# A change to a kernel

A Trainium2 kernel in raw Bass. Each change is traced through the code before it is run; then its result is given, and at the end why.

## The inputs

From the reference program:

~~~python
D_MODEL = 1024
BATCH = 1
SEQ = 1024
DEPTH = 2
GRID_W = 64
CTX_LEN = 256
N_MIXERS = 2
N_HYENA = (DEPTH + 1) // 2
N_MLA = DEPTH // 2
ALPHA = (2.0 * DEPTH) ** 0.25
BETA = (8.0 * DEPTH) ** -0.25
LN_EPS = 1e-6
RMS_EPS = 1e-6
HY_ORDER = 2
HY_EMB = 33
HY_FILT_W = 64
HY_TARGET = 1e-2
HY_FAST = 0.3
HY_SLOW = 1.5
MLA_HEADS = 8
Q_LORA = 384
KV_LORA = 256
QK_NOPE = 128
QK_ROPE = 64
V_DIM = 128
ROPE_BASE = 10000.0
ATTN_SCALE = (QK_NOPE + QK_ROPE) ** -0.5
Q_BLOCK = 128
D_FF = -(-8 * D_MODEL // (3 * 256)) * 256
kernel_name = "hybrid_hyena_mla_dit_block"
~~~

The reference program's inputs, by name, type and shape:

~~~text
x: float32 [1, 1024, 1024]
c: float32 [1, 1024]
ctx: float32 [1, 256, 1024]
c_ctx: float32 [1024]
mod_w: float32 [2, 1024, 6144]
mod_b: float32 [2, 6144]
ln_g: float32 [2, 2, 1024]
ln_b: float32 [2, 2, 1024]
hy_w_in: float32 [1, 1024, 3072]
hy_b_in: float32 [1, 3072]
hy_conv_w: float32 [1, 3, 3072]
hy_conv_b: float32 [1, 3072]
hy_fw1: float32 [1, 33, 64]
hy_fb1: float32 [1, 64]
hy_fw2: float32 [1, 64, 64]
hy_fb2: float32 [1, 64]
hy_fw3: float32 [1, 64, 4096]
hy_freq: float32 [1, 2, 64]
hy_fbias: float32 [1, 2, 1024]
hy_w_out: float32 [1, 1024, 1024]
hy_b_out: float32 [1, 1024]
mla_wdq: float32 [1, 1024, 384]
mla_gq: float32 [1, 384]
mla_wuq: float32 [1, 384, 1536]
mla_wdkv: float32 [1, 1024, 256]
mla_gkv: float32 [1, 256]
mla_wkr: float32 [1, 1024, 64]
mla_wuk: float32 [1, 256, 1024]
mla_wuv: float32 [1, 256, 1024]
mla_wo: float32 [1, 1024, 1024]
ffn_wg: float32 [2, 1024, 2816]
ffn_wu: float32 [2, 1024, 2816]
ffn_wd: float32 [2, 2816, 1024]
~~~

## The kernel

This version passes the check below. Parts that the changes do not touch are left out, as marked.

~~~python
from contextlib import ExitStack
import math
import numpy as np
import concourse.bass as bass
from concourse import mybir
F32 = mybir.dt.float32
F32R = mybir.dt.float32r
ACT = mybir.ActivationFunctionType
ALU = mybir.AluOpType
AX_X = mybir.AxisListType.X
P = 128
D = 1024
KD = D // P
L_X = 1024
L_C = 256
# ... lines 16 to 23 left out
CW = 256
NCH = D // CW
# ... lines 26 to 43 left out
def dft_constants(L):
    N = 2 * L
    NB = N // P
    S = 64 // NB
# ... lines 48 to 61 left out
    n2 = np.arange(NB)
# ... lines 63 to 94 left out
    for slot in range(2 * slots):
        for i in range(NB):
            c, rest = divmod(i, NB // 2)
            quarter, v = divmod(rest, 2)
# ... lines 99 to 111 left out
def filter_constants(L):
    N = 2 * L
    NB = N // P
# ... lines 115 to 122 left out
    nt = -t[m, 0].T
# ... lines 124 to 165 left out
def build(nc, a, out):
    NBX, NBC = 2 * L_X // P, 2 * L_C // P
# ... lines 168 to 170 left out
    NIT = NCH + 1
    STEPS = [("K", 0, q) for q in range(4)] + [("Z", 0, 0), ("S", 0, 0)]
    for it in range(NIT):
# ... lines 174 to 189 left out
    with ctx:
        def sem(name):
            return ctx.enter_context(nc.semaphore(name))
        def sb(stack, name, shape, dt=F32):
            return stack.enter_context(nc.sbuf_tensor(name, shape, dt))
# ... lines 195 to 209 left out
        with ExitStack() as s:
            Hs0 = sb(s, "Hs0", [P, KD, 2, T_ALL], F32R)
            with ExitStack() as s2:
                h2 = sb(s2, "h2", [P, NBX + NBC, 64])
# ... lines 214 to 289 left out
        with ExitStack() as s:
            s1 = [sb(s, f"s1_{i}", [P, 1024]) for i in range(2)]
            ksb = [sb(s, "ksb0", [P, 512])]
            dec = [sb(s, f"dec{i}", [P, CW]) for i in range(2)]
            t2k = sb(s, "t2k", [P, 8192])
            ksb += [sb(s, f"ksb{i}", [P, 512]) for i in (1, 2, 3)]
            kk = sb(s, "kk", [P, 4096])
            s1 += [sb(s, f"s1_{i}", [P, 1024]) for i in (2, 3)]
            w1 = [sb(s, f"w1_{i}", [P, 512]) for i in range(4)]
# ... lines 299 to 305 stand in the diff
            zbuf = sb(s, "zbuf", [P, 2048])
            ident = sb(s, "ident", [P, P])
            f1i = sb(s, "f1i", [P, 2, 64])
            sb(s, "fu_end", [P, 256])
# ... lines 310 to 316 stand in the diff
            sb(s, "xr_end", [P, 168])
            t2w = sb(s, "t2w", [P, 4096])
            gbuf = sb(s, "gbuf", [P, 2048])
            prod = [sb(s, f"prod{i}", [P, 2, 512]) for i in range(2)]
# ... lines 321 to 323 left out
        ps = ctx.enter_context(nc.psum_tensor("ps", [P, 8, 512], F32))
# ... lines 325 to 328 left out
        def mod(layer, which, k, c):
# ... lines 330 to 364 left out
        class Wino:
# ... lines 366 to 368 left out
            wsum, done = sem("wino_weight_summed"), sem("wino_product_done")
# ... lines 370 to 387 left out
            def at(self, U):
# ... lines 389 to 431 left out
        s_sw, s_jl = s_wr[0:4], s_wr[4:6]
# ... lines 433 to 451 left out
        s_zl, s_gl = sem("v_loaded"), sem("gate_loaded")
        s_af, s_ae = sem("bankA_full"), sem("bankA_emptied")
        s_bf, s_be = sem("bankB_full"), sem("bankB_emptied")
        s_dec, s_km = sem("decay_ready"), sem("filter_decayed")
# ... lines 456 to 461 stand in the diff
        s_zc = sem("context_z_moved")
        s_x2, s_x2a = sem("x_reloaded"), sem("residual_prepared")
        s_ml = sem("mla_constants_loaded")
        s_msq, s_mms = sem("latent_squared"), sem("latent_square_summed")
# ... lines 466 to 490 left out
        def bank(i, n=512):
            return ps[:, i, 0:n]
        def pair(i):
            return ps[:, i:i + 2, :]
        def rows64(i):
            return slice(64 * i, 64 * i + 64)
# ... lines 497 to 540 left out
        def stream_pe(pe, sm, tiles, X, T, before=None, per_k=None):
# ... lines 542 to 586 left out
        def mean(pe, L, S, b):
            pe.wait_ge(s_sum, L.sums)
            pe.matmul(bank(b, L.n_), ones[:], S[:, L.cols], start=True, stop=True).then_inc(L.mu, 1)
# ... lines 590 to 605 left out
        def deviation(act, L, b):
# ... lines 607 to 609 left out
            act.activation(L.rstd[:, 0:L.n_], bank(b, L.n_), ACT.Sqrt, bias=eps_t[:]).then_inc(L.std, 1)
# ... lines 611 to 613 left out
        def normed(dve, L):
            dve.wait_ge(L.rs, L.ci + 1)
            dve.wait_ge(L.sq, 4 * L.ci + 4)
            for h in L.order:
                r = R[:, 2 * h:2 * h + 2, L.cols]
                dve.tensor_tensor(r, r, L.rstd[:, 0:L.n_].unsqueeze(1).to_broadcast([P, 2, L.n_]), ALU.mult).then_inc(L.n, 1)
# ... lines 620 to 633 left out
        def first_half_residual(dve, L, ks):
            for k in ks:
                dve.wait_ge(L.n, L.normed_at(k // 2))
                dve.tensor_scalar(rst[:, k, :], R[:, k, L.cols], der[:, L.idx, 4, k:k + 1], der[:, L.idx, 5, k:k + 1],
                                  ALU.mult, ALU.add).then_inc(L.r, 1)
# ... lines 639 to 683 left out
        def add_out(dve, r, o, gate, emptied):
            dve.scalar_tensor_tensor(out=r, in0=o, scalar=gate, in1=r, op0=ALU.mult, op1=ALU.add).then_inc(emptied, 1)
# ... lines 686 to 689 left out
        def residual_prepare(act, t):
# ... lines 691 to 695 left out
            for c, (t0, n) in enumerate(((0, L_X), (L_X, L_C))):
                r = R[:, k, t0:t0 + n]
                act.activation(r, r, ACT.Identity, scale=ALPHA, bias=gb0[:, c, k:k + 1]).then_inc(s_x2a, 1)
# ... lines 699 to 738 left out
        def mix_x_low(dve, l, c, ks):
            for k in ks:
                dve.wait_ge(s_yhi, mix_x_at(l, c, k))
                dve.tensor_tensor(mix_lo[c][:, k, :], mix_x_raw(l, c, k), mix_hi[c][:, k, :].bitcast(F32), ALU.subtract
                                  ).then_inc(s_ylo, 1)
# ... lines 744 to 788 left out
        def mixer_out_act(act, l):
            L0, Lc = norms[2 * l, 0], norms[0, 2]
            for t in range(KD):
                if t + 3 < KD:
                    m = MIX_FIRST[l][t + 3]
                    if l == 0 and m in (4, 5):
                        act.wait_ge(s_af, A_END["B", NCH, 1])
# ... lines 796 to 980 left out
        def gu_act(act, w):
# ... lines 982 to 985 left out
            for U in range(w.units):
# ... lines 987 to 1017 left out
                if U + 3 < w.units:
                    ahead = w.at(U + 3)
# ... lines 1020 to 1032 left out
        def gu_dve(dve, w):
# ... lines 1034 to 1064 left out
            for U in range(w.units):
# ... lines 1066 to 1078 left out
                if U + 3 < w.units:
                    ahead = w.at(U + 3)
# ... lines 1081 to 1128 left out
        def down_high(act, w, v):
            i, kt = v // NP, v % NP
            if v == 0:
                act.wait_ge(w.done, w.DONE + w.unit(NP - 1, 2, 1) + 1)
            if v >= 3:
                unit_done(act, w, v - 3)
            if v == 3:
                act.wait_ge(w.done, w.DONE + w.units)
# ... lines 1137 to 1181 left out
        def down_dve(dve, w, count):
            dve.wait_ge(w.done, w.DONE + w.units)
# ... lines 1184 to 1199 left out
        def down_pe(pe, w):
            L = norms[2 * w.l + 1, 0]
            for v in range(7 * NP):
# ... lines 1203 to 1205 left out
                for mp in range(4):
# ... lines 1207 to 1219 left out
                    elif mp == 3:
                        mm.then_inc(w.done, 1)
# ... lines 1222 to 1356 left out
        RMS = rms_parts()
        RMS_Q = [0, 3, 5, 8, 10, 12]
        RMS_LAST = (2, 4, 8, 10, 13)
        def rms_squares(act, i):
            lat, K, dim, _, t0, n = RMS[i]
# ... lines 1362 to 1368 left out
        def rms_root(act, i):
            lat, K, dim, _, t0, n = RMS[i]
# ... lines 1371 to 1373 left out
            act.activation(mst[:, 0:n], bank(RMS_BANK[i], n), ACT.Sqrt, bias=eps_t[:], scale=float(D) / dim).then_inc(s_mst, 1)
        def rms_pe(pe, i):
            lat, K, dim, _, t0, n = RMS[i]
            for k in range(K):
                q = RMS_Q[i] + k
                pe.wait_ge(s_msq, q + 1)
                pe.matmul(bank(RMS_BANK[i], n), ones[:], msq[q % 2][:, 0:n], start=(k == 0), stop=(k == K - 1)).then_inc(s_mms, 1)
        def rms_scale(dve, i):
            lat, K, _, gname, t0, n = RMS[i]
# ... lines 1383 to 1387 left out
            for k in range(K):
                x = lat[:, k, t0:t0 + n]
                dve.scalar_tensor_tensor(out=x, in0=x, scalar=col(gname, k), in1=mrs[:, 0:n],
                                         op0=ALU.mult, op1=ALU.mult).then_inc(s_mn, 1)
# ... lines 1392 to 1402 left out
        def latents_pe(pe):
# ... lines 1404 to 1420 left out
            for c, (t0, n, _) in enumerate(CHUNKS[T_ALL]):
                pe.wait_ge(s_krt, c + 1)
                pe.matmul(bank(KROPE_BANK[c], n), dup[:], krt[:, t0:t0 + n], start=True, stop=True).then_inc(s_kkf, 1)
# ... lines 1424 to 1468 left out
        def krope_terms(dve, c):
# ... lines 1470 to 1472 left out
            dve.wait_ge(p_mla.free[t % 2], t // 2 + 1)
            dve.tensor_tensor(krt[:, t0:t0 + n], krt[:, t0:t0 + n], cs[:, t0:t0 + n], ALU.mult).then_inc(s_krt, 1)
        def series(it):
            return int(it == NCH)
# ... lines 1477 to 1491 stand in the diff
                if o:
                    EMPTIED_BEFORE["B", n["B"]], EMPTIED_BEFORE["B", n["B"] + 1] = n["d"] - 2, n["d"]
                else:
# ... lines 1495 to 1502 stand in the diff
            if kind == "K":
                KA_AT += [n["A"] + u for u in range(4)]
                KB_AT += [n["B"] + u for u in range(2)]
                K_DONE[it if it < NCH else NCH + o] = n["A"] + 4
            if kind == "Z":
                ZB_AT += [n["B"] + u for u in range(4)]
# ... lines 1509 to 1514 left out
        def filter_pair(it, quarter, p):
            return (2 * quarter + p, 2 * quarter + p + 8, it, it) if it < NCH else (p, p + 2, quarter, NCH + quarter)
# ... lines 1517 to 1532 left out
        def share(t, it):
            return t[:].rearrange("p (m t) -> p m t", m=2 if it < NCH else KD)
        def u_share(it, third):
            m0, m, t0, L = (2 * it, 2, 0, L_X) if it < NCH else (0, KD, L_X, L_C)
            return u_dram[KD * third + m0:KD * third + m0 + m, :, t0:t0 + L].rearrange("m p t -> p m t")
# ... lines 1538 to 1551 left out
        FIRST_USES = PROJ_Q + PROJ_K
        NU = len(USES[False])
        high = lambda uses: sum(kind not in "ro" for kind, _ in uses)
        NU_HI = high(USES[False])
        class Use:
            def __init__(self, h, last, name):
# ... lines 1558 to 1560 left out
                at, at_hi = (0, 0) if h is None else (h * NU + len(FIRST_USES), h * NU_HI + high(FIRST_USES))
# ... lines 1562 to 1571 left out
        def _(sp):
# ... lines 1573 to 1604 left out
            def filter_load(kb):
                cc = kb % NCH
                if kb >= 2:
                    sp.wait_ge(s_ae, K_DONE[kb - 2])
                sp.dma_start(fw3[kb % 2][:], a["fw3"][:, :, CW * cc:CW * (cc + 1)]).then_inc(s_jl[kb % 2], 16)
                sp.dma_start(dlt[kb % 2][:, 0:CW], a["k_delta"][0, CW * cc:CW * (cc + 1)].partition_broadcast(P)
                             ).then_inc(s_jl[kb % 2], 16)
                sp.dma_start(dlt[kb % 2][0:1, CW:CW + 512], a["fbrow"][cc:cc + 1, :]).then_inc(s_jl[kb % 2], 16)
            sp.wait_ge(s_xlo, KD)
            sp.wait_ge(s_fr, NFC + 1)
            sp.dma_start(nt[:, 0:NBX + NBC], a["k_nt"]).then_inc(s_cc, 16)
# ... lines 1616 to 1625 left out
            sp.dma_start(share(zbuf, 0), u_share(0, 2)).then_inc(s_zl, 16)
# ... lines 1627 to 1633 left out
            for kind, it, o, n in WALK:
                if kind == "K":
                    if it == NCH and o < 2:
                        filter_load(NCH + 2 + o)
                    if it < NCH and o == 3:
                        filter_load(it + 2)
                elif kind == "Z":
                    if o == 1 and it + 1 < NIT:
                        sp.wait_ge(s_af, A_END["Z", it, 1])
                        sp.dma_start(share(zbuf, it + 1), u_share(it + 1, 2)).then_inc(s_zl, 16)
                elif kind == "M" and o == 0:
                    if it == 0:
                        sp.wait_ge(s_ms, 16)
                    else:
# ... lines 1648 to 1656 stand in the diff
                elif kind == "B" and it < NCH:
                    sp.wait_ge(s_ae, A_END["B", it, 1])
                    sp.dma_start(z_dram[2 * it:2 * it + 2].rearrange("m p t -> p m t"), share(gbuf, it)).then_inc(s_zs, 16)
# ... lines 1660 to 1667 stand in the diff
                sp.dma_start(mix_raw[1][:, 4 * h:4 * h + 4, :],
                             z_dram[4 * h:4 * h + 4, :, 512:L_X].rearrange("m p t -> p m t")).then_inc(s_x[2 + h], 16)
            sp.wait_ge(s_ae, A_END["B", NCH, 1])
            sp.dma_start(mix_raw[2][:], share(gbuf, NCH)).then_inc(s_zc, 16)
# ... lines 1672 to 1700 left out
        def _(pool):
# ... lines 1702 to 1709 left out
            pool.memset(h2[64:P, 0, 0:1], 0.0).then_inc(s_fh, 1)
            pool.memset(h2[64:P, NBX, 0:1], 0.0).then_inc(s_fh, 1)
            with pool.Fori(5, 16) as i:
                mod_load(i)
            for kind, it, o, n in WALK:
# ... lines 1715 to 1722 left out
                elif kind == "Z":
                    for u in range(4):
                        b = n["B"] + u
                        pool.wait_ge(s_be, b + 1)
                        for c in range(2):
                            for h in range(2):
                                pool.dma_start(landing(t2z, it, h, c, u if it < NCH else 0, 0 if it < NCH else CW * u, CW),
                                               s1[b % 4][:, CW * (2 * h + c):CW * (2 * h + c + 1)]).then_inc(s_s1o[b % 4], 16)
                elif kind == "M":
                    for u in range(8):
                        d = n["d"] + u
                        pool.wait_ge(s_de, d + 1)
                        for h in range(2):
                            g, at = signal_part(it, 2 * (u // 2) + h + 8 * (u % 2))
                            pool.dma_start(by_group(t2w, it, g, CW * at, CW), w1[u % 7][:, CW * h:CW * (h + 1)]
                                           ).then_inc(s_w1o if u else s_w1a, 16)
# ... lines 1739 to 1761 left out
            for k in range(KD):
                pool.wait_ge(Lm.ht, Lm.HT + k + 1)
                r = R[:, k, 0:L_X]
                pool.tensor_scalar(r, r, der[:, 1, 4, k:k + 1], der[:, 1, 5, k:k + 1], ALU.mult, ALU.add).then_inc(Lm.r, 1)
# ... lines 1766 to 1773 left out
        def _(act):
# ... lines 1775 to 1777 left out
            def arguments(layer, rows):
                for ch in range(NFC):
                    act.wait_ge(s_fp, NFC * layer + ch + 1)
                    act.activation(fa[0:rows, 512 * ch:512 * ch + 512], ps[0:rows, ch, :], ACT.Identity,
                                   scale=turns[0:rows, 0, layer:layer + 1],
                                   bias=turns[0:rows, 1, layer:layer + 1]).then_inc(s_fa, 1)
            arguments(0, 64)
            for ch in range(NFC):
                act.wait_ge(s_fr, ch + 1)
                x = fa[0:64, 512 * ch:512 * ch + 512]
                act.activation(x, x, ACT.Sin, scale=2 * math.pi).then_inc(s_fs, 1)
# ... lines 1789 to 1796 left out
            def bias(i, j, first):
# ... lines 1798 to 1805 left out
                if first:
                    act.wait_ge(s_fr, NFC + 1)
                    for ch in range(3 * j, 3 + 2 * j):
                        for r in range(2):
                            sine = act.activation(h2[rows64(r), 4 * ch:4 * ch + 4, :], fa[rows64(r), 512 * ch:512 * ch + 512].rearrange(
                                "p (a b) -> p a b", b=P)[:, :, rows64(r)], ACT.Sin, scale=2 * math.pi)
# ... lines 1812 to 1814 left out
            def sent_out(b):
                act.wait_ge(s_bf, b + 1)
                if b >= 4:
                    act.wait_ge(s_s1o[b % 4], s1_sent(b, b % 4))
                to, of = s1[b % 4][:].rearrange("p (r c) -> p r c", r=2), pair(SETS_B[b % 2])
# ... lines 1820 to 1851 stand in the diff
                elif kind == "M":
                    tail = it == NCH and o == 1
                    if tail:
                        for h in range(2):
                            act.wait_ge(s_x[h], 48)
                            mix_x_high(act, 0, 0, range(4 * h, 4 * h + 4))
                    for u in range(8):
                        d = n["d"] + u
                        act.wait_ge(s_df, d + 1)
                        if u == 7:
                            act.wait_ge(s_w1a, 32 * (d // 8 + 1))
                        act.activation(w1[u % 7][:], bank(SETS_D[o][u // 2 % 2] + u % 2), ACT.Copy).then_inc(s_de, 1)
                        if tail and u == 5:
# ... lines 1865 to 1873 left out
            for c, (t0, n, _) in enumerate(CHUNKS[T_ALL]):
                act.wait_ge(s_kkf, c + 1)
                act.activation(kks[:, 0, t0:t0 + n], bank(KROPE_BANK[c], n), ACT.Copy).then_inc(s_kkh, 1)
# ... lines 1877 to 1901 left out
            def head(h, first, last):
# ... lines 1903 to 1906 left out
                def used(pair):
                    if pair >= 2:
                        act.wait_ge(s_mf, Use(h, last, ("o", pair - 2)).full)
                    elif not first:
                        act.wait_ge(s_mf, Use(h - 1, False, ("o", pair + 2)).full)
# ... lines 1912 to 1944 left out
            def final(L):
                for k in range(KD):
                    act.wait_ge(L.n, L.normed_at(k // 2))
                    r = R[:, k, L.cols]
                    act.activation(r, r, ACT.Identity, scale=col("ln_g", 24 + k), bias=col("ln_b", 24 + k)).then_inc(s_final, 1)
# ... lines 1950 to 1955 left out
        def _(pe):
# ... lines 1957 to 1980 left out
            for q in range(4, 6):
                mm = pe.matmul(ps[:, 6, 24 + 2 * q:26 + 2 * q], junk[:, P * q:P * (q + 1)], cols("pick", 0, 2), start=True, stop=True)
# ... lines 1983 to 1989 left out
            def bank_b_free(b):
                if b >= 2:
                    pe.wait_ge(s_be, b - 1)
                if ("B", b) in EMPTIED_BEFORE:
                    pe.wait_ge(s_de, EMPTIED_BEFORE["B", b])
# ... lines 1995 to 2002 stand in the diff
                pe.wait_ge(s_ae, au + 4)
                bank_b_free(b)
                for way in range(2):
                    for r, v in QUARTERS:
                        mm = pe.matmul(ps[rows64(v), SETS_B[b % 2] + r, :], f1[rows64(r), which, way, rows64(r ^ i)],
                                       ksb[2 * ((kp + v) % 3) + way][rows64(r), :], start=way == 0, stop=way == 1)
                mm.then_inc(s_bf, 1)
            def signal_forward(au, b, zu, which):
                pe.wait_ge(s_ae, au + 1)
                bank_b_free(b)
                for h in range(2):
                    for r, v in QUARTERS:
                        mm = pe.matmul(ps[rows64(v), SETS_B[b % 2] + r, CW * h:CW * (h + 1)], f1[rows64(r), which, 0, rows64(h)],
                                       zsb[zu % 2][rows64(r), CW * v:CW * (v + 1)], start=True, stop=True)
                mm.then_inc(s_bf, 1)
            def forward_held(count):
                for what, *args in held[:count]:
                    (filter_forward if what == "K" else signal_forward)(*args)
                del held[:count]
            held = []
            for kind, it, o, n in WALK:
                which = series(it)
                g0 = NBX * which
                if kind == "K":
                    for p in range(2):
                        first, second, cc, kb = filter_pair(it, o, p)
# ... lines 2029 to 2040 stand in the diff
                        forward_held(1)
                    held += [("K", n["A"], n["B"] + i, 8 * it + 2 * o, which, i) for i in range(2)]
                elif kind == "Z":
                    if o == 0:
                        pe.wait_ge(s_zl, 16 * (it + 1))
                        if it == 0:
# ... lines 2047 to 2062 stand in the diff
                    for u in range(4):
# ... lines 2064 to 2070 stand in the diff
                                mm = pe.matmul(ps[rows64(c), SETS_S[u % 2] + r, CW * h:CW * (h + 1)],
                                               st[rows64(r), const_at(it, e), 0:64],
                                               t2k[rows64(r), 512 * e + CW * o:512 * e + CW * (o + 1)], start=True, stop=True)
                        mm.then_inc(s_kf, 1)
                        forward_held(1)
                elif kind == "M":
                    if held and held[0][0] == "Z":
                        forward_held(1)
                    sent(pe, B_END["Z", it, o])
                    if it == 0 and o == 0:
# ... lines 2081 to 2089 stand in the diff
                            pe.wait_ge(s_ae, n["A"])
                        if 2 <= u < 8:
                            pe.wait_ge(s_pr, n["z"] + u - 1)
                        if u < 8:
                            for v in range(2):
                                for r, c in QUARTERS:
                                    e = u + 8 * c
                                    mm = pe.matmul(ps[rows64(c), SETS_C[o][u % 2] + r, CW * v:CW * (v + 1)],
                                                   st[rows64(r), const_at(it, e), 64 * v:64 * v + 64],
                                                   t2z[rows64(r), CW * e:CW * (e + 1)], start=True, stop=True)
                            mm.then_inc(s_zf, 1)
                        forward_held(1)
                        if u >= 1:
                            y = u - 1
                            pe.wait_ge(s_pr, n["z"] + y + 1)
                            if y == 0 and o == 1:
                                pe.wait_ge(s_be, n["B"] - 1)
                            if y == 2 and o == 0:
                                pe.wait_ge(s_ae, n["A"])
                            if y == 2 and o == 1:
                                pe.wait_ge(s_be, n["B"])
# ... lines 2111 to 2121 left out
                else:
                    if it == NCH and o == 1:
                        pe.wait_ge(s_de, N_Z)
                        mix_pe(pe, 0, 0)
                    pe.wait_ge(s_w1a, 32 * (n["d"] // 8))
                    pe.wait_ge(s_w1o, 32 * 7 * (n["d"] // 8))
                    for u in range(4):
                        au = n["A"] + u
                        bank_a_free(au)
                        for k in range(8):
                            if it < NCH:
# ... lines 2133 to 2142 stand in the diff
            down_pe(pe, wn[0])
            context_down_pe(pe, wn[0])
            latents_pe(pe)
            pe.wait_ge(s_kk, 3)
            pe.wait_ge(s_mn, 3 * 2 + 2 * 3)
# ... lines 2148 to 2172 left out
            def head(h, first, last):
# ... lines 2174 to 2191 left out
                def outputs(pair):
                    use = begin(h, last, ("o", pair))
                    pe.wait_ge(s_md, Use(h, last, (f"t{2 * pair + 1}", 2)).emptied)
# ... lines 2195 to 2241 left out
        def _(dve):
# ... lines 2243 to 2273 left out
            dve.tensor_tensor(turns[:, 1, :], turns[:, 0, :], cols("fb", 0, 2), ALU.mult).then_inc(s_fbf, 1)
# ... lines 2275 to 2291 left out
            dve.tensor_copy(junk[:, 0:512], bank(5)).then_inc(s_modadd, 1)
            dve.tensor_copy(junk[:, 512:768], bank(7, 256)).then_inc(s_modadd, 1)
# ... lines 2294 to 2296 left out
            dve.tensor_tensor(modf[:, 32:36], ps[:, 6, 32:36], modb[:, 32:36], ALU.add).then_inc(s_ms, 3)
# ... lines 2298 to 2323 left out
            def short_conv(i, j, first):
                dve.wait_ge(p_in.free[j], i * 3 + 3)
                dve.tensor_scalar(bcol[:, j:j + 1], vecs[:, bass.ds(i * 2 + (j + 2 + VEC["b_in"]), 1)], 1.0, None,
                                  ALU.mult).then_inc(s_bc, 1)
# ... lines 2328 to 2332 left out
                dve.tensor_scalar(o, ubuf[j][:, 0:n], tap(0), b, ALU.mult, ALU.add).then_inc(s_cv, 1)
                dve.wait_ge(s_cv, (i * 2 + j) * 2 + 1)
                dve.scalar_tensor_tensor(out=o, in0=ubuf[j][:, 1:n + 1], scalar=tap(1), in1=o,
                                         op0=ALU.mult, op1=ALU.add).then_inc(s_cv, 1)
                dve.wait_ge(s_cv, (i * 2 + j) * 2 + 2)
                dve.scalar_tensor_tensor(out=o, in0=ubuf[j][:, 2:n + 2], scalar=tap(2), in1=o,
                                         op0=ALU.mult, op1=ALU.add).then_inc(s_u, 1)
# ... lines 2340 to 2349 left out
            def modulations(idx, layer, sh):
# ... lines 2351 to 2362 left out
                if idx == 2:
                    for c in range(2):
                        link(dve.tensor_tensor(gb0[:, c, :], modv[:, 0, 16:24, c], cols("b_out", 0, 8), ALU.mult))
            MODULATED = {("S", 1, 0): (0, 0, 3), ("S", 1, 1): (1, 1, 0), ("S", 2, 0): (2, 1, 3)}
            biased = 0
            for kind, it, o, n in WALK:
                if kind == "K":
                    for u in range(4):
                        first, second, cc, kb = filter_pair(it, o, u // 2)
                        ku, au = 16 * it + 4 * o + u, n["A"] + u
                        dve.wait_ge(s_af, au + 1)
                        dve.wait_ge(s_dec, ku + 1)
# ... lines 2375 to 2382 stand in the diff
                            dve.wait_ge(s_km, biased)
                            dve.tensor_tensor(ksb_at(ku)[0:1, :], ksb_at(ku)[0:1, :], dlt[kb % 2][0:1, CW:CW + 512],
                                              ALU.add).then_inc(s_ae, 1)
                        else:
                            decayed.then_inc(s_ae, 1)
# ... lines 2388 to 2393 stand in the diff
                        modulations(*MODULATED[kind, it, o])
                elif kind == "Z":
                    if it == 0 and o == 0:
                        dve.wait_ge(s_us[0], 12 * 32)
                        dve.wait_ge(s_us[1], 12 * 32)
                    for u in range(4):
                        zu, au = 8 * it + 4 * o + u, n["A"] + u
# ... lines 2401 to 2412 stand in the diff
                        if u % 2 == 1 and zi >= 3:
                            dve.wait_ge(s_df, zi - 1)
                        if u % 2 == 0 and zi >= 2:
                            dve.wait_ge(s_dm, DM_AT + zi // 2)
                        dve.tensor_tensor(prod[zi % 2][:].rearrange("p r (v c) -> p r v c", v=2),
# ... lines 2418 to 2423 stand in the diff
                    dve.wait_ge(s_gl, 16 * (2 * it + o + 1))
                    for u in range(4):
                        au = n["A"] + u
# ... lines 2427 to 2436 stand in the diff
            mix_low(dve, 0, 2)
            count = [1]
            dve.memset(sum_a[:], 0.0).then_inc(s_sum, 1)
            mixer_out_dve(dve, 0, count)
# ... lines 2441 to 2445 left out
            for c, (t0, n, _) in enumerate(CHUNKS[T_ALL]):
                dve.wait_ge(s_kkh, c + 1)
                dve.tensor_tensor(kks[:, 1, t0:t0 + n], bank(KROPE_BANK[c], n), kks[:, 0, t0:t0 + n].bitcast(F32),
                                  ALU.subtract).then_inc(s_kk, 1)
            def take(h, last, name):
# ... lines 2451 to 2453 left out
                if use.kind == "r":
                    dve.wait_ge(s_mf, use.full)
                    dve.tensor_tensor(msq[use.g][:], src, cs[:, t0:t0 + n], ALU.mult).then_inc(s_md, 1)
# ... lines 2457 to 2476 left out
            def rotary(h, last, at):
                for c in range(2):
                    take(h, last, ("r", c))
                for c, (t0, n, _) in enumerate(CHUNKS[L_X]):
                    dve.wait_ge(s_rh, at + (c + 1))
# ... lines 2482 to 2488 left out
            def head(h, first, last):
                def row_max(qt):
# ... lines 2491 to 2493 left out
                    dve.tensor_scalar(mx[:, qt % 2, 1:2], mx[:, qt % 2, 0:1], -SCALE, None, ALU.mult).then_inc(s_mx, 1)
                def normalise(qt):
# ... lines 2496 to 2498 left out
                    dve.tensor_scalar(pr[qt % 2][:], pr[qt % 2][:], mx[:, qt % 2, 3:4], None, ALU.mult).then_inc(s_pn, 1)
# ... lines 2500 to 2542 left out
def kernel(**inputs):
# ... lines 2544 to 2546 left out
    def tiles(w, m=P):
        K, M = w.shape
# ... lines 2549 to 2598 left out
~~~

## The check

Each version is built for the chip and then run in the instruction-level simulator with its race detector on. The run must end, and the outputs must be finite and agree with the reference within bounds. A version can fail by a data race, a semaphore race, a deadlock, NaN or inf, wrong values, a read of memory that it has not written, or a refusal by the build. The simulator fills memory that was never written with NaN and refuses most reads of bytes that still belong to an earlier tile.

## Change 1, to the kernel above

~~~diff
--- before.py
+++ after.py
@@ -299,7 +299,7 @@
             mi = sb(s, "mi", [P, NBX + NBC, P])
             h2_keep = sb(s, "h2_keep", [P, NBX + NBC, 64])
             ksb += [sb(s, f"ksb{i}", [P, 512]) for i in (4, 5)]
-            sb(s, "h2_keep_end", [P, 256])
+            dec.append(sb(s, "dec2", [P, CW]))
             t2z = sb(s, "t2z", [P, 4096])
             zsb = [sb(s, f"zsb{i}", [P, 512]) for i in range(2)]
             sb(s, "uo_end", [P, 32])
@@ -310,7 +310,7 @@
             mib = sb(s, "mib", [P, NBX + NBC, P])
             st = sb(s, "st", [P, NBX + NBC, P])
             f1 = sb(s, "f1", [P, 2, 2, P])
-            sb(s, "f1_end", [P, 256])
+            dec.append(sb(s, "dec3", [P, CW]))
             nt = sb(s, "nt", [P, 24])
             fw3 = [sb(s, f"fw3_{i}", [P, 2, CW]) for i in range(2)]
             dlt = [sb(s, f"dlt{i}", [P, CW + 512]) for i in range(2)]
@@ -456,6 +456,7 @@
         s_s1o = [sem(f"s1_slot_sent{i}") for i in range(4)]
         s_w1a, s_w1o = sem("w1_first_sent"), sem("w1_sent")
         s_kf, s_ke = sem("kernel_spectrum_full"), sem("kernel_spectrum_kept")
+        s_kd = sem("filter_spectrum_kept_by_dve")
         s_zf, s_pr = sem("signal_spectrum_full"), sem("products_ready")
         s_df, s_de = sem("inverse_full"), sem("inverse_emptied")
         s_zs = sem("z_stored")
@@ -1477,15 +1478,21 @@
         WALK = []
         A_END, B_END = {}, {}
         S1_SENT, EMPTIED_BEFORE, KEPT_BEFORE = [], {}, {}
+        A_BANK, A_FREE, a_last = [], [], {bank_: 0 for bank_ in (0, 1, 6, 7)}
         n = dict(A=0, B=0, k=0, z=0, d=0)
         for kind, it, o in STEPS:
             WALK.append((kind, it, o, dict(n)))
+            for x in range(n["A"], n["A"] + 4 if kind in "KZB" else 0):
+                u = x - n["A"]
+                A_BANK.append(6 * (u // 2) + u % 2 if kind == "K" else u % 2)
+                A_FREE.append(a_last[A_BANK[x]])
+                a_last[A_BANK[x]] = x + 1
             n["A"] += 4 if kind in "KZB" else 0
             n["B"] += {"K": 2, "Z": 4}.get(kind, 0)
             S1_SENT += {"K": [(kind, 2)] * 2, "Z": [(kind, 4)] * 4}.get(kind, [])
             if kind == "S":
                 n["k"] += 4
-                KEPT_BEFORE[n["B"]] = n["k"] - 1
+                KEPT_BEFORE[n["B"]] = n["k"] // 2
             if kind == "M":
                 n["z"] += 8
                 n["d"] += 8
@@ -1495,8 +1502,8 @@
                     EMPTIED_BEFORE["A", n["A"]] = EMPTIED_BEFORE["A", n["A"] + 1] = n["d"]
             A_END[kind, it, o], B_END[kind, it, o] = n["A"], n["B"]
         N_Z = n["z"]
-        BANK_A, SETS_B = (0, 1), (4, 2)
-        SETS_C, SETS_D, SETS_S = ((4, 2), (6, 0)), ((6, 0), (4, 2)), (4, 6)
+        SETS_B = (4, 2)
+        SETS_C, SETS_D, SETS_S = ((4, 2), (0, 6)), ((6, 0), (4, 2)), (4, 6)
         QUARTERS = [(r, c) for c in range(2) for r in range(2)]
         KA_AT, KB_AT, ZB_AT, K_DONE = [], [], [], [0] * (2 * NCH)
         for kind, it, o, n in WALK:
@@ -1648,9 +1655,11 @@
                         sp.wait_ge(s_zs, 16 * it)
                     sp.dma_start(share(gbuf, it), u_share(it, 0)).then_inc(s_gl, 16)
                 elif kind == "B" and o == 0:
-                    sp.wait_ge(s_ae, A_END["B", it, 0])
-                    sp.dma_start(share(gbuf, it), u_share(it, 1)).then_inc(s_gl, 16)
-                    if it == NCH:
+                    if it < NCH:
+                        sp.wait_ge(s_ae, A_END["B", it, 0])
+                        sp.dma_start(share(gbuf, it), u_share(it, 1)).then_inc(s_gl, 16)
+                    else:
+                        sp.wait_ge(s_kf, n["k"])
                         for h in range(2):
                             sp.dma_start(mix_raw[0][:, 4 * h:4 * h + 4, :],
                                          z_dram[4 * h:4 * h + 4, :, 0:512].rearrange("m p t -> p m t")).then_inc(s_x[h], 16)
@@ -1660,8 +1669,12 @@
             sent(sp, B_END["Z", NCH, 1])
             for t in range(3):
                 mix_load(sp, 0, t)
+            sp.wait_ge(s_ae, A_END["B", NCH, 0])
+            sp.dma_start(share(gbuf, NCH), u_share(NCH, 1)).then_inc(s_gl, 16)
             sp.wait_ge(s_df, N_Z)
             sp.wait_ge(s_pr, N_Z)
+            sp.wait_ge(s_w1a, 32 * (N_Z // 8))
+            sp.wait_ge(s_w1o, 32 * 7 * (N_Z // 8))
             for k in MIX_FIRST[0][:KD - 1]:
                 sp.dma_start(R[:, k, :], a["x_t"][:, k, :]).then_inc(s_x2, 16)
             for h in range(2):
@@ -1820,32 +1833,42 @@
                 if S1_SENT[b][0] == "Z":
                     to, of = s1[b % 4][:].rearrange("p (v r c) -> p r v c", r=2, c=P), of.rearrange("p r (v c) -> p r v c", c=P)
                 act.activation(to, of, ACT.Copy).then_inc(s_be, 1)
-            taken = 0
+            def decays(quarter):
+                it, o = quarter // 4, quarter % 4
+                kb = it if it < NCH else NCH + o
+                act.wait_ge(s_jl[kb % 2], 48 * (kb // 2 + 1))
+                for u in range(4):
+                    ku = 4 * quarter + u
+                    at = NBX + u if it == NCH else ku % 16
+                    if ku >= 4:
+                        act.wait_ge(s_ae, KA_AT[ku - 4] + 1)
+                    act.activation(dec[ku % 4][:], dlt[kb % 2][:, 0:CW], ACT.Exp, scale=nt[:, at:at + 1]).then_inc(s_dec, 1)
+            taken, ahead = 0, 0
             for kind, it, o, n in WALK:
+                quarter = 4 * it + o
                 if kind == "K":
-                    for u in range(4):
-                        first, second, cc, kb = filter_pair(it, o, u // 2)
-                        ku = 16 * it + 4 * o + u
-                        at = NBX + u if it == NCH else 4 * o + u
-                        act.wait_ge(s_jl[kb % 2], 48 * (kb // 2 + 1))
-                        if ku >= 2:
-                            act.wait_ge(s_ae, KA_AT[ku - 2] + 1)
-                        act.activation(dec[ku % 2][:], dlt[kb % 2][:, 0:CW], ACT.Exp, scale=nt[:, at:at + 1]).then_inc(s_dec, 1)
-                        if u % 2 == 1 and taken < n["B"]:
-                            sent_out(taken)
-                            taken += 1
-                elif kind == "Z":
+                    if ahead == quarter:
+                        decays(quarter)
+                        ahead += 1
+                    for b in range(taken, n["B"]):
+                        sent_out(b)
+                    taken = n["B"]
+                    done = quarter
+                else:
+                    for b in range(taken, n["B"]):
+                        sent_out(b)
+                    taken = n["B"]
+                    if ahead == done + 1 and ahead < 4 * NIT:
+                        decays(ahead)
+                        ahead += 1
+                if kind == "Z":
                     for u in range(4):
                         for b in range(taken, n["B"] + u):
                             sent_out(b)
                         taken = n["B"] + u
-                else:
-                    for b in range(taken, n["B"]):
-                        sent_out(b)
-                    taken = n["B"]
                 if kind == "S":
                     act.wait_ge(s_pr, 8 * (2 * it + o))
-                    for u in range(4):
+                    for u in (0, 2):
                         act.wait_ge(s_kf, n["k"] + u + 1)
                         act.activation(kk[:, 1024 * u:1024 * u + 1024].rearrange("p (a r c) -> p r a c", a=2, r=2),
                                        pair(SETS_S[u % 2]).rearrange("p r (a c) -> p r a c", a=2), ACT.Copy).then_inc(s_ke, 1)
@@ -1995,8 +2018,8 @@
                 if b in KEPT_BEFORE:
                     pe.wait_ge(s_ke, KEPT_BEFORE[b])
             def bank_a_free(au):
-                if au >= 2:
-                    pe.wait_ge(s_ae, au - 1)
+                if A_FREE[au]:
+                    pe.wait_ge(s_ae, A_FREE[au])
                 if ("A", au) in EMPTIED_BEFORE:
                     pe.wait_ge(s_de, EMPTIED_BEFORE["A", au])
             def filter_forward(au, b, kp, which, i):
@@ -2029,12 +2052,13 @@
                         ku, au = 16 * it + 4 * o + 2 * p, n["A"] + 2 * p
                         if p == 0:
                             pe.wait_ge(s_jl[kb % 2], 48 * (kb // 2 + 1))
-                        if au:
-                            pe.wait_ge(s_ae, au)
                         bank_a_free(au)
+                        bank_a_free(au + 1)
+                        if p == 1 and o == 0 and it:
+                            pe.wait_ge(s_kd, n["k"] // 2)
                         for c, n2 in enumerate((first, second)):
                             for r in range(2):
-                                mm = pe.matmul(ps[rows64(c), BANK_A[r], :], h2[rows64(r), g0 + n2, :],
+                                mm = pe.matmul(ps[rows64(c), A_BANK[au + r], :], h2[rows64(r), g0 + n2, :],
                                                fw3[kb % 2][rows64(r)].rearrange("p o c -> p (o c)"), start=True, stop=True)
                                 if c == 1:
                                     mm.then_inc(s_af, 1)
@@ -2047,16 +2071,18 @@
                             pe.wait_ge(s_cm, 2 * 16)
                     else:
                         pe.wait_ge(s_ae, A_END["B", it, 0])
+                    lag = len(held)
                     for u in range(4):
                         au = n["A"] + u
                         bank_a_free(au)
                         for v, n2 in enumerate(signal_phases(it, u)):
                             at, step = (n2, NBX) if it < NCH else (2 * L_C * u + n2, NBC)
-                            mm = pe.transpose(ps[:, BANK_A[au % 2], P * v:P * (v + 1)],
+                            mm = pe.transpose(ps[:, A_BANK[au], P * v:P * (v + 1)],
                                               zbuf[:, at:at + step * (P - 1) + 1:step], ident[:])
                         mm.then_inc(s_af, 1)
-                        forward_held(2)
-                        held = [("Z", au, n["B"] + u, 8 * it + 4 * o + u, which)]
+                        if u or not lag:
+                            forward_held(len(held) - (lag // 2 if o or u < 3 else 0))
+                        held.append(("Z", au, n["B"] + u, 8 * it + 4 * o + u, which))
                 elif kind == "S":
                     sent(pe, B_END["K", it, 3])
                     pe.wait_ge(s_be, n["B"] - 1)
@@ -2064,7 +2090,7 @@
                         if u == 1 and n["d"]:
                             pe.wait_ge(s_de, n["d"] - 2)
                         if u >= 2:
-                            pe.wait_ge(s_ke, n["k"] + u - 1)
+                            pe.wait_ge(s_kd if u % 2 else s_ke, n["k"] // 2 + 1)
                         for h in range(2):
                             for r, c in QUARTERS:
                                 e = 2 * u + h + 8 * c
@@ -2081,9 +2107,12 @@
                         pe.wait_ge(s_ci, 2 * 16)
                     for u in range(9):
                         if u == 0:
-                            pe.wait_ge(s_ke, 4 * (2 * it + o + 1))
+                            pe.wait_ge(s_ke, 2 * (2 * it + o + 1))
+                            pe.wait_ge(s_kd, 2 * (2 * it + o + 1))
                         if u == 0 and o == 0:
                             pe.wait_ge(s_be, n["B"] - 1)
+                        if u == 0 and o == 1:
+                            pe.wait_ge(s_ae, n["A"] - (2 if held else 0))
                         if u == 1 and o == 0:
                             pe.wait_ge(s_be, n["B"])
                         if u == 1 and o == 1:
@@ -2133,10 +2162,11 @@
                                 at = CW * (8 * (u % 2) + k) + P * (u // 2)
                             else:
                                 at = 4 * CW * (k % 4) + P * (2 * u + k // 4)
-                            mm = pe.matmul(ps[:, BANK_A[au % 2], 64 * k:64 * k + 64], t2w[:, at:at + P],
+                            mm = pe.matmul(ps[:, A_BANK[au], 64 * k:64 * k + 64], t2w[:, at:at + P],
                                            f1i[:, which, :], start=True, stop=True)
                         mm.then_inc(s_af, 1)
-                        forward_held(2)
+                        if u == 1:
+                            forward_held(2)
             pe.wait_ge(s_const, 1)
             mixer_out_pe(pe, 0)
             gu_pe(pe, wn[0])
@@ -2375,8 +2405,8 @@
                         if ku >= 6:
                             dve.wait_ge(s_bf, KB_AT[(ku // 2 - 3) // 2 * 2 + 1] + 1)
                         decayed = dve.tensor_tensor(ksb_at(ku)[:].rearrange("p (o c) -> p o c", o=2),
-                                                    bank(BANK_A[au % 2]).rearrange("p (o c) -> p o c", o=2),
-                                                    dec[ku % 2][:].unsqueeze(1).to_broadcast([P, 2, CW]), ALU.mult)
+                                                    bank(A_BANK[au]).rearrange("p (o c) -> p o c", o=2),
+                                                    dec[ku % 4][:].unsqueeze(1).to_broadcast([P, 2, CW]), ALU.mult)
                         if u % 2 == 0 and first == 0:
                             biased += 1
                             decayed.then_inc(s_km, 1)
@@ -2388,6 +2418,11 @@
                         if it == 0 and u % 2 == 1:
                             last_mods(LAST_MODS[ku // 2:ku // 2 + 1])
                 elif kind == "S":
+                    dve.wait_ge(s_pr, 8 * (2 * it + o))
+                    for u in (1, 3):
+                        dve.wait_ge(s_kf, n["k"] + u + 1)
+                        dve.tensor_copy(kk[:, 1024 * u:1024 * u + 1024].rearrange("p (a r c) -> p r a c", a=2, r=2),
+                                        pair(SETS_S[1]).rearrange("p r (a c) -> p r a c", a=2)).then_inc(s_kd, 1)
                     if it == 0 and o == 0:
                         last_mods(LAST_MODS[8:])
                     if (kind, it, o) in MODULATED:
@@ -2401,12 +2436,13 @@
                         dve.wait_ge(s_af, au + 1)
                         if zu >= 2:
                             dve.wait_ge(s_bf, ZB_AT[zu - 2] + 1)
-                        dve.tensor_copy(zsb[zu % 2][:], bank(BANK_A[au % 2])).then_inc(s_ae, 1)
+                        dve.tensor_copy(zsb[zu % 2][:], bank(A_BANK[au])).then_inc(s_ae, 1)
                 elif kind == "M":
                     tail = it == NCH and o == 1
                     if tail:
-                        mix_x_low(dve, 0, 0, range(KD))
-                    dve.wait_ge(s_ke, 4 * (2 * it + o + 1))
+                        mix_x_low(dve, 0, 0, range(4))
+                    dve.wait_ge(s_ke, 2 * (2 * it + o + 1))
+                    dve.wait_ge(s_kd, 2 * (2 * it + o + 1))
                     for u in range(8):
                         zi = n["z"] + u
                         dve.wait_ge(s_zf, zi + 1)
@@ -2418,6 +2454,8 @@
                                           pair(SETS_C[o][u % 2]).rearrange("p r (v c) -> p r v c", v=2),
                                           kk[:, 512 * u:512 * (u + 1)].rearrange("p (r c) -> p r c", r=2).unsqueeze(2)
                                           .to_broadcast([P, 2, 2, CW]), ALU.mult).then_inc(s_pr, 1)
+                        if tail and 1 <= u < 5:
+                            mix_x_low(dve, 0, 0, range(u + 3, u + 4))
                         if tail and u == 7:
                             mix_low(dve, 0, 0)
                 elif kind == "B":
@@ -2427,10 +2465,10 @@
                         if it < NCH:
                             tok = lambda x: x[:, L_X * (u // 2):L_X * (u // 2 + 1)].rearrange("p (a b) -> p a b", b=NBX)[
                                 :, :, 8 * (u % 2):8 * (u % 2) + 8]
-                            y = bank(BANK_A[au % 2]).rearrange("p (b a) -> p a b", a=64)
+                            y = bank(A_BANK[au]).rearrange("p (b a) -> p a b", a=64)
                         else:
                             tok = lambda x: x[:, 512 * u:512 * (u + 1)].rearrange("p (c a b) -> p c a b", c=2, b=NBC)
-                            y = bank(BANK_A[au % 2]).rearrange("p (c b a) -> p c a b", c=2, a=64)
+                            y = bank(A_BANK[au]).rearrange("p (c b a) -> p c a b", c=2, a=64)
                         dve.wait_ge(s_af, au + 1)
                         dve.tensor_tensor(tok(zbuf if o == 0 else gbuf), y, tok(gbuf), ALU.mult).then_inc(s_ae, 1)
             mix_low(dve, 0, 1)
~~~

### Trace

**Step 1. The hunks in order.**
- Fillers `h2_keep_end` and `f1_end` become `dec2` and `dec3`, still `[P, 256]` F32, so every address stays.
- A new semaphore `s_kd` is added.
- `A_BANK`, `A_FREE` and `a_last` are added. K units use banks 0, 1, 6, 7; Z and B units use 0, 1. `KEPT_BEFORE` becomes `n["k"] // 2`.
- `SETS_D[0]` goes from (6, 0) to (0, 6).
- SP: the context gate load moves after the walk, mix loads wait on `s_kf`, and waits on `s_w1a` and `s_w1o` are added before the R reload.
- ACT: `decays` runs one quarter ahead over four `dec` slots; S copies only u = 0, 2.
- PE: bank waits, `lag` handling of `held`, S waits, M waits, and B forwarding only at u == 1.
- DVE: four `dec` slots, S copies of u = 1, 3 with `s_kd`, split `mix_x_low`.

**Step 2. The new `dec` slots.** Unit ku writes `dec[ku % 4]` after `s_ae >= KA_AT[ku - 4] + 1`, the DVE multiply that last read that slot. DVE waits `s_dec >= ku + 1`, and ACT increments once per unit in ku order. At ku = 4 the wait is on unit 0; at ku = 7, on unit 3. The slot rotation holds. What occupied those two fillers in the earlier phase is in lines left out, so the first write of `dec[2]` cannot be checked further.

**Step 3. K banks.** For p = 0, `A_BANK[au + r]` gives 0, 1; for p = 1, `au = n["A"] + 2` gives 6, 7. DVE reads `bank(A_BANK[au])` with its own unit index: u = 0, 1 hold r = 0, 1 of pair 0. The indices match. `A_FREE` holds the preceding user's index plus one, and `s_ae` is incremented by DVE in unit order, so a free wait covers the previous A user of that bank. It does not cover S, C or D users of 6, 7; those need other waits.

**Step 4. S split between ACT and DVE.** u = 0, 2 use `SETS_S[0]` = 4 (banks 4, 5), read by ACT; u = 1, 3 use 6 (banks 6, 7), read by DVE. PE at u = 2 waits `s_ke >= n["k"] // 2 + 1`, and at u = 3 `s_kd` of the same value. With n["k"] = 0 that is 1, then for the second S 3. Each semaphore gains 2 per S, so both name the first copy of this S. M waits for 2 * (2*it + o + 1) on both. `KEPT_BEFORE` guards only b = `n["B"]`, even, thus set 4, which in S only ACT reads. DVE may read PSUM and write fp32 SBUF, and `kk` reuse is held by `s_pr >= 8 * (2 * it + o)`. This part is sound.

**Step 5. D banks for o = 0.** `SETS_D[o][u // 2 % 2] + u % 2` now yields banks 0, 1, 6, 7, 0, 1, 6, 7 for y = 0..7. Formerly it was 6, 7, 0, 1, 6, 7, 0, 1. Does y = 0 overwrite an undrained Z unit in bank 0? M first runs `sent(pe, B_END["Z", it, o])`; each Z forward waited `s_ae >= au + 1`, so all Z units are drained. Banks 6, 7 at y = 2 follow the `s_kd` wait at u == 0. The entry side closes.

**Step 6. Who next uses banks 6, 7 after M o = 0?** S at u = 1 does, with
`if u == 1 and n["d"]: pe.wait_ge(s_de, n["d"] - 2)`.
After M(0, 0), n["d"] = 8, so the wait is for 6. ACT increments `s_de` per copied unit in order, so 6 means d = 0..5 are copied. Under the old table d = 4, 5 were the last in banks 6, 7, so the value was exact. Under the new table d = 6, 7 lie in banks 6, 7 and may still be unread. S u = 1 writes both through `SETS_S[u % 2] + r`.

Does another wait cover it? S also waits `sent(pe, B_END["K", it, 3])` and `s_be >= n["B"] - 1`; ACT makes the `sent_out` copies behind both before the M copies, so they say nothing of d = 6, 7. ACT's own order puts its copies of d = 6, 7 before its S copies, but PE writes before those.

**Step 7. Does S directly follow M o = 0?** The step order (174 to 189) is left out. A B step in between would pass `bank_a_free`, whose `EMPTIED_BEFORE["A", n["A"]]` is the full n["d"], and would close the hole. The printed lines point the other way: n["d"] - 2 matches only the old (6, 0) table with M o = 0 as predecessor, since o = 1 puts no D in banks 6, 7. The new `p == 1 and o == 0 and it` wait on `s_kd` also has purpose only if S(it, 1) precedes K(it + 1, 0). So the race is strongly suggested rather than fully printed.

**Step 8. M o = 1 entry.** u = 0 writes `SETS_C[1][0]` = banks 6, 7 after
`pe.wait_ge(s_ae, n["A"] - (2 if held else 0))`.
In Z with o = 1 and lag 2, `held` runs [K, K, Z0], then [Z0, Z1], [Z1, Z2], and ends as [Z2, Z3]. If M followed at once, one is forwarded and `sent(pe, B_END["Z", it, o])` would wait on the unforwarded Z3, a deadlock. If S followed, `s_be >= n["B"] - 1` would wait on held Z2. If K follows, its two `forward_held(1)` drain them and leave [K, K]. Then n["A"] - 2 leaves K units u = 2, 3 unguarded, exactly the ones in banks 6, 7, and M u = 0 writes there while DVE may be reading them. The full wait for n["A"] comes only at u = 1. This too rests on the hidden order, but a K between Z and M gives a second unordered write.

**Step 9. The rest.** The late context gate load waits `A_END["B", NCH, 0]`, and DVE's `s_gl` count keeps its order, because loads on `gbuf` remain in sequence. The mix loads before it do not read `gbuf`. With `s_w1a` and `s_w1o` the R reload waits for more than before. `mix_x_low` is done in chunks 0 to 3, then 4 to 7 at u = 1..4, all eight covered. B's `forward_held(2)` at u == 1 drains at most two entries, which is what a K step leaves.

**Step 10. Weighing.** Dec slots, S split and gate load hold. The swapped `SETS_D[0]` against the unchanged `n["d"] - 2` is first: S(0, 1) would overwrite banks 6, 7 while ACT still copies d = 6, 7. The Trainium skill's PSUM page says the hardware does not arbitrate such a meeting of two engines on one bank. The `n["A"] - 2` wait points to the same class. The forecast is a data race in PSUM, with the hidden step order as the main doubt.

Verdict before the run: it fails with a data race (chance of passing: 27 in 100).

### Result

The version passed the check.

## Why change 1 passed

A near version failed with a data race:

~~~text
RaceCondition: Single-core race (core 0)
WRITE(dec0) without proper synchronization with prior op READ(dec0) which is DVE instruction #521, but this WRITE is only synchronized with DVE instructions through #517.
Prior Instruction I-22486 : DVE TensorTensor wait:S[decay_ready]>=3 out=[dt.float32@ksb2_set:[[512, 128], [1, 512]]] in=[dt.float32@ps_set+3072:[[4096, 128], [1, 512]], dt.float32@dec0_set:[[256, 128], [0, 2], [1, 256]]] op=AluOpType.mult  update:S[bankA_emptied]++1
[cut]
~~~

From that version to this one:

~~~diff
--- before.py
+++ after.py
@@ -2082,5 +2082,5 @@
                         mm.then_inc(s_af, 1)
                         if u or not lag:
-                            forward_held(len(held) - lag // 2)
+                            forward_held(len(held) - (lag // 2 if o or u < 3 else 0))
                         held.append(("Z", au, n["B"] + u, 8 * it + 4 * o + u, which))
                 elif kind == "S":
@@ -2407,5 +2407,5 @@
                         decayed = dve.tensor_tensor(ksb_at(ku)[:].rearrange("p (o c) -> p o c", o=2),
                                                     bank(A_BANK[au]).rearrange("p (o c) -> p o c", o=2),
-                                                    dec[ku % 2][:].unsqueeze(1).to_broadcast([P, 2, CW]), ALU.mult)
+                                                    dec[ku % 4][:].unsqueeze(1).to_broadcast([P, 2, CW]), ALU.mult)
                         if u % 2 == 0 and first == 0:
                             biased += 1
~~~

The near version broke in the `dec` ring, whose two ends are on different engines. ACT fills `dec[ku % 4]` after `act.wait_ge(s_ae, KA_AT[ku - 4] + 1)`, which proves only that DVE finished unit ku - 4. That suffices only if no unit between ku - 4 and ku reads the slot, which DVE's `dec[ku % 4][:]` ensures: slot 0 is read at units 0 and 4.

The near version kept `dec[ku % 2][:]` on DVE. The reported reader waits `decay_ready>=3`, so it is unit 2. It reads bank 6 (`ps_set+3072`, 6 × 512) and `dec0`, since 2 % 2 is 0. The unnamed write is likely the `Exp` of unit 4, whose wait covers unit 0 only. Unit 2 would also take unit 0's decay instead of its own.

The rule comes from the code, and the message confirms it: writer and reader must index the ring by the same modulus, and the wait must reach back no further than that modulus.

The bank changes hold too. `SETS_D` stays `((6, 0), (4, 2))`, so d = 4, 5 are the last in banks 6, 7 after M o = 0, and `n["d"] - 2` covers them. `SETS_C[1]` is now `(0, 6)`, so M o = 1 starts in banks 0, 1, which `n["A"] - 2` frees after a K step.

On a chip. No chip run of this version is shown, and a pass in the simulator leaves that open.

The trace in hindsight. Step 1 misread the tuple line, and steps 5 to 8 and 10 built on it. In `SETS_C, SETS_D, SETS_S = ((4, 2), (0, 6)), ((6, 0), (4, 2)), (4, 6)` the swapped pair belongs to `SETS_C[1]`; `SETS_D[0]` is still `(6, 0)`. Pairing the three names with the three values would have shown it.

Step 5's D banks are therefore 6, 7, 0, 1, 6, 7, 0, 1, and d = 6, 7 lie in banks 0, 1. Step 6's race does not exist, whatever step comes before S. Step 7 took `n["d"] - 2` as a leftover of an old table, though that table is still in force.

Step 8 put M o = 1, u = 0 in banks 6, 7. It writes 0, 1; banks 6, 7 come at u = 1, where step 8 itself places the full wait on `n["A"]`. The passing version has neither fault.

Step 2 reached the right result on `dec`, but did not quote DVE's `dec[ku % 4]`, the line that decides it.

To carry over. When a change permutes banks in a tuple assignment, pair each name with its value before recounting any wait. When a ring grows, check that the writer's index, the reader's index and the wait distance all use the new size.
